# A change to a kernel

A Trainium2 kernel in raw Bass. Each change is traced through the code before it is run; then its result is given, and at the end why.

## The inputs

From the reference program:

~~~python
D_MODEL = 1024
BATCH = 1
SEQ = 1024
DEPTH = 1
CHUNK = 64
D_POOL = D_MODEL // 2
POOL_WINDOWS = (2, 4, 8, 16)
POOL_GROUPS = len(POOL_WINDOWS)
POOL_GC = D_POOL // POOL_GROUPS
D_MLSTM = D_MODEL // 2
N_HEADS = 4
HEAD_DIM = D_MLSTM // N_HEADS
CONV_K = 4
N_GROUPS = 4
EXPERTS_PER_GROUP = 8
N_EXPERTS = N_GROUPS * EXPERTS_PER_GROUP
TOP_K = 2
D_EXPERT = D_MODEL // 2
MOE_BLOCK = 128
EPS = 1e-6
SPLIT_SIZES = (D_POOL, D_MLSTM, D_MLSTM, D_MLSTM, D_MLSTM, N_HEADS, N_HEADS, D_MODEL, D_MODEL)
N_IN = sum(SPLIT_SIZES)
DEPTH_2 = 2
HEAD_DIM_2 = 64
BLOCK = 128
A_HEADS = 8
A_KV_HEADS = 2
A_WINDOW = 128
B_HEADS = 8
B_CONFIGS = ((128, 1), (512, 4), (2048, 16))
NUM_BUCKETS = 32
MAX_DISTANCE = 2048
C_HEADS = 16
C_Q_RANK = 256
C_KV_RANK = 128
C_NOPE = 64
C_ROPE = 32
C_V = 64
ROPE_THETA = 10000.0
A_WIDTH = A_HEADS * HEAD_DIM_2
A_KV_WIDTH = A_KV_HEADS * HEAD_DIM_2
B_WIDTH = B_HEADS * HEAD_DIM_2
AB_WIDTH = A_WIDTH + B_WIDTH
C_WIDTH = C_HEADS * C_V
def setup_inputs(seed=0):
    out = dict(first_inputs(seed))
    for name, value in second_inputs(seed + 1).items():
        if name != "x":
            out[name + "_2"] = value
    return out
def setup_inputs(seed=0):
    import zlib
    import numpy as np
    out = dict(_drawn_inputs(seed))
    spreads = {}
    factors = {'b_rg': 8.0,
     'b_re': 6.155,
     'norm_w_2': 8.0,
     'ab_sinks_2': 64.0,
     'c_q_norm_2': 8.0,
     'c_kv_norm_2': 8.0,
     'final_norm_2': 8.018}
    for name, (base, spread) in spreads.items():
        noise = np.random.default_rng([zlib.crc32(name.encode()), seed]).standard_normal(out[name].shape)
        drawn = base * np.exp(spread * noise) if base else spread * noise
        out[name] = __import__('jax').numpy.asarray(drawn.astype(out[name].dtype))
    for name, factor in factors.items():
        out[name] = (out[name] * factor).astype(out[name].dtype)
    return out
~~~

## The kernel

This version passes the check below. Parts that the changes do not touch are left out, as marked.

~~~python
import math
from contextlib import ExitStack
import numpy as np
import concourse.bass as bass
from concourse import mybir
ALU = mybir.AluOpType
ACT = mybir.ActivationFunctionType
AX = mybir.AxisListType
F32 = mybir.dt.float32
F32R = mybir.dt.float32r
I32 = mybir.dt.int32
P = 128
S = 1024
D = 1024
NT = S // P
KT = D // P
HALF = 512
# ... lines 18 to 35 left out
NEG = -1.0e30
# ... lines 37 to 59 left out
C_HEADS, C_QR, C_KVR, C_NOPE, C_ROPE, C_V = 16, 256, 128, 64, 32, 64
# ... lines 61 to 100 left out
    def sem(self, name):
        self.sems.append(self.nc.alloc_semaphore(f"{self.tag}_{name}"))
        return self.sems[-1]
class Chain:
    def __init__(self, engine, sem):
        self.engine, self.sem, self.n = engine, sem, 0
# ... lines 107 to 120 left out
        sc = Scope(nc, ctx, "const")
        filled, made = sc.sem("filled"), sc.sem("made")
# ... lines 123 to 150 left out
        sc = Scope(nc, ctx, "load")
# ... lines 152 to 156 left out
            def _(sp):
                for t in range(0, NT, 2):
                    sp.dma_start(K["X"][:, t, :], x[t * P:(t + 1) * P, :]).then_inc(loaded[t], 16)
            @block.scalar
            def _(act):
                for t in range(1, NT, 2):
                    act.dma_start(K["X"][:, t, :], x[t * P:(t + 1) * P, :]).then_inc(loaded[t], 16)
                for t in range(NT):
                    act.wait_ge(loaded[t], 16)
                    if t >= 2:
                        act.wait_ge(summed, t - 1)
                    square_sum(act, K, t, squares[:, t % 2, :], summed)
# ... lines 169 to 206 left out
    X, ps, ident = K["X"], K["ps"], K["ident"]
    with ExitStack() as ctx:
        sc = Scope(nc, ctx, tag)
# ... lines 210 to 216 left out
        units = [(half, k) for half in range(NH) for k in range(KT)]
        with nc.Block() as block:
            @block.sync
            def _(sp):
                sp.dma_start(gcol[:, :], g.rearrange("(k p) -> p k", p=P)).then_inc(g_loaded, 16)
            @block.scalar
            def _(act):
                act.wait_ge(var_ready, 1)
                act.activation(std[:, :], var[:, :], ACT.Sqrt).then_inc(std_ready, 1)
                act.wait_ge(rs_ready, 1)
                for t in range(1, NT, 2):
                    act.activation(h[:, t, :], X[:, t, :], ACT.Copy, scale=rs[:, t:t + 1]).then_inc(h_act, 1)
                act.wait_ge(g_loaded, 16)
                for u, (half, k) in enumerate(units):
                    act.wait_ge(turned, u + 1)
                    act.activation(halves[:, 0, k, half * HALF:(half + 1) * HALF], ps[:, u % 8, :], ACT.Copy,
                                   scale=gcol[:, k:k + 1]).then_inc(out_act, 1)
            @block.vector
            def _(dve):
                dve.tensor_scalar(var[:, :], K["ss"][:, :], 1.0 / D, EPS, ALU.mult, ALU.add).then_inc(var_ready, 1)
                dve.wait_ge(std_ready, 1)
                dve.reciprocal(rs[:, :], std[:, :]).then_inc(rs_ready, 1)
                dve.wait_ge(rs_ready, 1)
                dve.wait_ge(g_loaded, 16)
                for t in range(0, NT, 2):
                    dve.tensor_scalar(h[:, t, :], X[:, t, :], rs[:, t:t + 1], None, ALU.mult).then_inc(h_dve, 1)
                for u, (half, k) in enumerate(units):
                    dve.wait_ge(out_act, u + 1)
                    cols = slice(half * HALF, (half + 1) * HALF)
                    dve.scalar_tensor_tensor(out=halves[:, 1, k, cols], in0=ps[:, u % 8, :], scalar=gcol[:, k:k + 1],
                                             in1=halves[:, 0, k, cols].bitcast(F32), op0=ALU.mult, op1=ALU.subtract).then_inc(out_dve, 1)
            @block.tensor
            def _(pe):
                for u, (half, k) in enumerate(units):
                    tiles = (half + 1) * NT // NH
                    pe.wait_ge(h_dve, tiles // 2)
                    pe.wait_ge(h_act, tiles // 2)
                    if u >= 8:
                        pe.wait_ge(out_dve, u - 7)
                    for j in range(4):
                        mm = pe.transpose(ps[:, u % 8, j * P:(j + 1) * P], h[:, half * 4 + j, k * P:(k + 1) * P], ident[:, :])
                    mm.then_inc(turned, 1)
def mixer_projections(nc, K, M, h, w_in, b_if, conv_q, conv_k, w_pool, pool_scale, invcnt):
    ps = K["ps"]
# ... lines 261 to 264 left out
        sc = Scope(nc, ctx, "proj")
# ... lines 266 to 268 left out
        acc = nc.alloc_sbuf_tensor_at("proj_acc", [P, 2, PAD + S], F32, offset=M["y_at"] + 2 * (PAD + S) * 4)
# ... lines 270 to 283 left out
        consts, evac, made = sc.sem("consts"), sc.sem("evac"), sc.sem("made")
        conv_done, silu_done, pool_done, chain = sc.sem("conv_done"), sc.sem("silu_done"), sc.sem("pool_done"), sc.sem("chain")
        gate_dve, gate_act, rows = sc.sem("gate_dve"), sc.sem("gate_act"), sc.sem("rows")
# ... lines 287 to 307 left out
            def _(sp):
                for part in range(2):
                    sp.dma_start(wif_raw[:, :, 32 * part:32 * part + HEADS],
                                 tiled_rows(w_in[:, COL_I + part * HEADS:COL_I + (part + 1) * HEADS])).then_inc(wif_loaded, 16)
                for n, (kind, j, col) in enumerate(tiles):
                    if made_before(n):
                        sp.wait_ge(made, made_before(n))
                    sp.dma_start(w_raw[:, slot(n), 1, :, :], tiled_rows(w_in[:, col:col + P])).then_inc(loaded[slot(n)], 16)
# ... lines 316 to 539 left out
    ps, ident = K["ps"], K["ident"]
    qT, kT, v, G, RT, SP = M["qT"], M["kT"], M["v"], M["G"], M["RT"], M["SP"]
    SCALE = DH ** -0.5
    E = DH + 1
    with ExitStack() as ctx:
        sc = Scope(nc, ctx, "ml")
# ... lines 546 to 550 left out
        C, ex, pt, kw, inter, num = tiles
# ... lines 552 to 556 left out
        scores, gb, kt_done, e_ready, e_done, p_done, kw_done = [sc.sem(x) for x in
            ("scores", "gb", "kt_done", "e_ready", "e_done", "p_done", "kw_done")]
# ... lines 559 to 703 left out
    ps = K["ps"]
    with ExitStack() as ctx:
        sc = Scope(nc, ctx, "merge")
# ... lines 707 to 716 left out
            def _(sp):
                for n in range(2 * KT):
                    j, which = n // 2, n % 2
                    if n >= 3:
                        sp.wait_ge(W["split"], n - 2)
                    col = (COL_GA, COL_GB)[which] + j * P
                    sp.dma_start(raw[:, n % 3, :, :], tiled_rows(w_in[:, col:col + P])).then_inc(W["loaded"][n % 3], 16)
                    if which == 0:
                        if j >= 2:
                            sp.wait_ge(done, 8 * (j - 1))
                        for b, src in enumerate((w_br_a, w_br_b)):
                            sp.dma_start(wb[:, j % 2, b, :, :], tiled_rows(src[:, j * P:(j + 1) * P])).then_inc(loaded[j % 2], 16)
# ... lines 729 to 751 left out
            def _(act):
                for n in range(3):
                    high_weights(act, W, n)
                for j in range(KT):
                    for which in range(2):
                        n = 2 * j + which
                        for half in range(NH):
                            act.wait_ge(done, 4 * n + 2 * half + 1)
                            if j:
                                act.wait_ge(out_sem, 2 * (j - 1) + half + 1)
                            act.activation(sg[:, 2 * half + which, :], ps[:, 4 * half + which, :], ACT.Sigmoid).then_inc(sig, 1)
                        if n + 3 < 2 * KT:
                            high_weights(act, W, n + 3)
# ... lines 765 to 783 left out
def project_norm(nc, K, mT, w_out, x_dram, g, hT, h_dram, tag, room=None):
    X, ps = K["X"], K["ps"]
# ... lines 786 to 788 left out
        sc = Scope(nc, ctx, tag)
# ... lines 790 to 804 left out
            def _(sp):
                for p in range(2 * CHUNKS):
                    if p >= 2:
                        sp.wait_ge(w_split, p - 1)
                    n, kh = p // 2, p % 2
                    sp.dma_start(raw[:, p % 2, :, :], tiled_rows(w_out[kh * KH * P:(kh + 1) * KH * P, n * N:(n + 1) * N])).then_inc(loaded[p % 2], 16)
                sp.dma_start(N2["grow"][:, :], g.partition_broadcast(P)).then_inc(N2["g_loaded"], 16)
                for t in range(NT):
                    sp.wait_ge(N2["ready"], t + 1)
                    sp.dma_start(h_dram[t * P:(t + 1) * P, :], h[:, t % HELD, :]).then_inc(first_stored if t < NT - HELD else N2["stored"], 16)
                sp.wait_ge(N2["stored"], 16 * HELD)
# ... lines 816 to 881 left out
            def _(pe):
                for n in range(CHUNKS):
                    pe.wait_ge(w_split, 2 * n + 2)
                    for t in range(NT):
                        u = n * NT + t
                        if n == 0:
                            pe.wait_ge(m_split, t + 1)
                        if u >= BANKS:
                            pe.wait_ge(out_sem, u - BANKS + 1)
                        for k in range(KT):
                            mm = multiply_split(pe, ps[:, u % BANKS, 0:N], (m[:, 0, k, t * P:(t + 1) * P], m[:, 1, k, t * P:(t + 1) * P]),
                                                (w[:, n % 2, 0, k, :], w[:, n % 2, 1, k, :]), k == 0, k == KT - 1)
                        mm.then_inc(done, 1)
                        if n == CHUNKS - 1 and t >= 3:
                            norm_turn(pe, K, N2, t - 3, h, (6, 7))
                for t in range(NT - 3, NT):
                    norm_turn(pe, K, N2, t, h, (6, 7))
# ... lines 899 to 901 left out
        sc = Scope(nc, ctx, tag)
# ... lines 903 to 909 left out
            def _(sp):
                sp.dma_start(grow[:, :], g.partition_broadcast(P)).then_inc(g_loaded, 16)
                for t in range(NT):
                    sp.wait_ge(done, t + 1)
                    sp.dma_start(out[t * P:(t + 1) * P, :], X[:, t, :]).then_inc(stored, 16)
                sp.wait_ge(stored, 16 * NT)
            @block.scalar
            def _(act):
                act.wait_ge(var_ready, 1)
                act.activation(std[:, :], var[:, :], ACT.Sqrt).then_inc(std_ready, 1)
                for t in range(NT):
                    act.wait_ge(done, t + 1)
                    if t >= 2:
                        act.wait_ge(summed, t - 1)
                    square_sum(act, K, t, squares[:, t % 2, :], summed)
            @block.vector
            def _(dve):
                link = Chain(dve, chain)
                dve.tensor_scalar(var[:, :], K["ss"][:, :], 1.0 / D, EPS, ALU.mult, ALU.add).then_inc(var_ready, 1)
                dve.wait_ge(std_ready, 1)
                link(dve.reciprocal(rs[:, :], std[:, :]))
                dve.wait_ge(g_loaded, 16)
                for t in range(NT):
                    dve.scalar_tensor_tensor(out=X[:, t, :], in0=X[:, t, :], scalar=rs[:, t:t + 1], in1=grow[:, :],
                                             op0=ALU.mult, op1=ALU.mult).then_inc(done, 1)
def route_experts(nc, K, R, rows_T, wd_raw_at, h_dram, y_dram, w_rg, b_rg, w_re, b_re, w_gate, w_up, w_down):
    ps, ident = K["ps"], K["ident"]
# ... lines 937 to 939 left out
        sc = Scope(nc, ctx, "moe")
# ... lines 941 to 1151 left out
                pe.matmul(by_tile, K["ones"][:, :], passed[:, 0:NT, :].rearrange("p t e -> p (t e)"), start=False, stop=True)
# ... lines 1153 to 1399 left out
        sc = Scope(nc, ctx, "comb")
# ... lines 1401 to 1406 left out
            def _(sp):
                for t in range(NT):
                    for i in range(TOP_K):
                        at = i * S + t * P
                        sp.dma_start(ys[:, i, t, :], y_dram[at:at + P, :]).then_inc(got[t], 16)
            @block.scalar
            def _(act):
                for t in range(NT):
                    act.wait_ge(added, TOP_K * (t + 1))
                    if t >= 2:
                        act.wait_ge(summed, t - 1)
                    square_sum(act, K, t, squares[:, t % 2, :], summed)
            @block.vector
            def _(dve):
                for t in range(NT):
                    dve.wait_ge(got[t], 16 * TOP_K)
                    for i in range(TOP_K):
                        if i:
                            dve.wait_ge(added, TOP_K * t + i)
                        dve.scalar_tensor_tensor(out=X[:, t, :], in0=ys[:, i, t, :], scalar=R["gate"][:, i, t:t + 1], in1=X[:, t, :],
                                                 op0=ALU.mult, op1=ALU.add).then_inc(added, 1)
# ... lines 1428 to 1454 left out
    ps = K["ps"]
# ... lines 1456 to 1459 left out
        sc = Scope(nc, ctx, "abp")
# ... lines 1461 to 1466 left out
        made, evac = sc.sem("made"), sc.sem("evac")
        high_made, full_made = sc.sem("high_made"), sc.sem("full_made")
        tables_in, rb_ready, strips_made, strips, strips_out, ones_set = [sc.sem(n) for n in
            ("tables_in", "rb_ready", "strips_made", "strips", "strips_out", "ones_set")]
# ... lines 1471 to 1482 left out
        units = []
# ... lines 1484 to 1516 left out
            def _(sp):
                for n, (kind, i, col) in enumerate(tiles):
                    if n >= 3:
                        sp.wait_ge(W["split"], n - 2)
                    s = n % 3
                    if kind == "qa":
                        for j in range(2):
                            c0 = COL_QA + (i + 4 * j) * HD
                            sp.dma_start(raw[:, s, :, j * HD:(j + 1) * HD], tiled_rows(w_in[:, c0:c0 + HD])).then_inc(W["loaded"][s], 16)
                    else:
                        sp.dma_start(raw[:, s, :, :], tiled_rows(w_in[:, col:col + P])).then_inc(W["loaded"][s], 16)
# ... lines 1528 to 1660 left out
    n, kh = p // 2, p % 2
# ... lines 1662 to 1687 left out
        cols = slice(t * P, (t + 1) * P)
# ... lines 1689 to 1706 left out
def add_out(dve, K, O, N=None):
    X, ps = K["X"], K["ps"]
# ... lines 1709 to 1716 left out
        cols = slice(n * OUT_N, (n + 1) * OUT_N)
# ... lines 1718 to 1737 left out
def ab_attention(nc, K, va, va_at, oT, oT_at, vb_dram, G_dram, parts, den_dram, sinks, w_out, x_dram):
    ps, ident = K["ps"], K["ident"]
    HEADS_ALL = A_HEADS + B_HEADS
    RING, SUMS = 4, 3
    with ExitStack() as ctx:
        sc = Scope(nc, ctx, "att")
        kx, qx = [nc.alloc_sbuf_tensor_at(f"att_{n}", [P, RING, S], F32, offset=K["X_at"] + i * RING * S * 4) for i, n in enumerate(("kx", "qx"))]
        cp = sc.sb("cp", [P, 2, S])
# ... lines 1746 to 1766 left out
        rc = nc.alloc_sbuf_tensor_at("att_rc", [P, S], F32, offset=K["sel_at"])
# ... lines 1768 to 1770 left out
        sk_loaded, sk_ready, antis, ones_set, sel_set, sel_ready = [sc.sem(n) for n in
            ("sk_loaded", "sk_ready", "antis", "ones_set", "sel_set", "sel_ready")]
# ... lines 1773 to 1780 left out
        s_made, add_done, e_done, v_made, copied_out, den_out, den_in, inverted, inv_out, inv_in, scaled, pooled = [sc.sem(n) for n in
            ("s_made", "add_done", "e_done", "v_made", "copied_out", "den_out", "den_in", "inverted", "inv_out", "inv_in", "scaled", "pooled")]
# ... lines 1783 to 1835 left out
        for H in range(HEADS_ALL):
# ... lines 1837 to 1843 left out
        NG = len(groups)
# ... lines 1845 to 1852 left out
        for G, H0, H1, skip in ((1, 0, 8, EARLY), (2, 8, 12, 0)):
# ... lines 1854 to 1857 left out
        COPY_LAG, INVERT_LAG, SCALE_LAG = 3, 6, 8
        copy_at = {last_of[H] + COPY_LAG: H for H in range(HEADS_ALL)}
        invert_at = {last_of[H] + INVERT_LAG: H for H in range(HEADS_ALL)}
        scale_at = {last_of[H] + SCALE_LAG: H for H in range(HEADS_ALL)}
        END = NG + SCALE_LAG
# ... lines 1863 to 1903 left out
        with nc.Block() as block:
            @block.sync
            def _(sp):
                def reversed_strips(j):
# ... lines 1908 to 1911 left out
                    base = G_dram[h:h + nh, c, x0:x0 + 1]
                    src = bass.AP(tensor=base.tensor, offset=base.offset, ap=[[1, P], [len(DILATIONS) * BAND, nh], [1, HALF // nh]])
                    sp.dma_start(rev[:, j % 4, :].rearrange("p (h j) -> p h j", h=nh), src).then_inc(rev_loaded[j % 4], 16)
                def tiles(e):
# ... lines 1916 to 1919 left out
                    qt, qh = q_place(H)
                    kt, kh = k_place(H)
                    sp.dma_start(kx[0:HD, s, :], parts[part_of(kt, c), 1, kh * HD:(kh + 1) * HD, :]).then_inc(ring_loaded[s], 16)
                    sp.dma_start(qx[0:HD, s, :], parts[part_of(qt, BY_PARITY if H >= A_HEADS and c == 0 else c), 1, qh * HD:(qh + 1) * HD, :]).then_inc(ring_loaded[s], 16)
                def shift_row(e):
                    H, c = entries[e]
                    G, first = (0, 0) if H < A_HEADS else (1, A_HEADS) if H < A_HEADS + 4 else (2, A_HEADS + 4)
# ... lines 1927 to 1932 left out
                rows = vb_dram.rearrange("(n p) c -> p n c", p=P)
# ... lines 1934 to 2003 left out
            def _(pool):
                pool.memset(anti[:, :], 0.0).then_inc(antis, 1)
                pool.wait_ge(antis, 1)
                pool.affine_select(out=anti[:, :], in_=anti[:, :], compare_op=ALU.not_equal, fill=1.0, base=1 - P,
                                   pattern=[[1, P]], channel_multiplier=1).then_inc(antis, 1)
# ... lines 2009 to 2019 left out
                for odd in range(2):
                    half = sel.rearrange("p (i o) n -> p i o n", o=2)[:, :, odd, (1 - odd) * HD:(2 - odd) * HD]
                    pool.affine_select(out=half, in_=half, compare_op=ALU.not_equal, fill=1.0, base=-odd,
                                       pattern=[[-2, 4], [0, HD]], channel_multiplier=1).then_inc(sel_set, 1)
# ... lines 2024 to 2032 left out
                for g in range(END + 1):
                    if g in scale_at:
                        H = scale_at[g]
                        rows = slice((H % 2) * HD, (H % 2 + 1) * HD)
# ... lines 2037 to 2045 left out
            def _(pe):
# ... lines 2047 to 2080 left out
                def scores(g):
                    H, first, last, units = groups[g]
# ... lines 2083 to 2099 left out
                def values(g):
                    H, first, last, units = groups[g]
                    odd = H % 2
                    acc = 2 * (H % 2)
# ... lines 2104 to 2120 left out
                    for (c, r, n, w), off in zip(units, offs):
# ... lines 2122 to 2128 left out
                        if c == 2:
                            pieces = [(ps[:, acc + r % 2, :].rearrange("p (t x) -> p x t", x=4)[:, r // 2, :], p)]
                        elif c == 1:
                            pieces = [(ps[:, acc + r % 2, :].rearrange("p (m x) -> p x m", x=2)[:, r // 2, n * P:n * P + w], p)]
                        elif H >= A_HEADS:
                            pieces = [(ps[:, acc + j, n * P // 2:(n * P + w) // 2], p[:, j * w // 2:(j + 1) * w // 2]) for j in range(2)]
                        elif w == 2 * P and n % 4 < 3:
                            pieces = [(ps[:, acc + n // 4, (n % 4) * P:(n % 4 + 2) * P], p)]
                        else:
                            pieces = [(ps[:, acc + (n + j) // 4, ((n + j) % 4) * P:((n + j) % 4 + 1) * P], p[:, j * P:(j + 1) * P]) for j in range(w // P)]
# ... lines 2139 to 2166 left out
            def _(act):
# ... lines 2168 to 2181 left out
                for g in range(NG + COPY_LAG):
# ... lines 2183 to 2198 left out
                    if g in copy_at:
# ... lines 2200 to 2203 left out
                        acc = 2 * (H % 2)
# ... lines 2205 to 2211 left out
            def _(dve):
                def rows_item(n):
# ... lines 2214 to 2220 left out
                    base = 32 * G
# ... lines 2222 to 2270 left out
                def add(g):
                    H, first, last, units = groups[g]
# ... lines 2273 to 2321 left out
def gate_latents(nc, K, C, h, oT, w_in, q_norm, kv_norm, positions, inv_freq, x_dram):
    ps, ident = K["ps"], K["ident"]
    with ExitStack() as ctx:
        sc = Scope(nc, ctx, "lat")
# ... lines 2326 to 2336 left out
        loaded, made, copied, summed, var_ready, std_ready, ang_ready, tables, scaled, roped, turned, chain, out_act, out_dve = [sc.sem(n) for n in
# ... lines 2338 to 2506 left out
def latent_queries(nc, K, C, w_qb):
    ps, ident = K["ps"], K["ident"]
# ... lines 2509 to 2511 left out
        sc = Scope(nc, ctx, "lq")
# ... lines 2513 to 2520 left out
        rope_loaded, spread, c_made, c_split, w_made, w_split, made, act_done, dve_done, roped, rope_out = [sc.sem(n) for n in
            ("rope_loaded", "spread", "c_made", "c_split", "w_made", "w_split", "made", "act_done", "dve_done", "roped", "rope_out")]
        units = [("v", t) for t in range(4)] + [("nope", 0), ("nope", 1), ("table", 0), ("table", 1)]
# ... lines 2524 to 2539 left out
            def _(sp):
                for i in range(2):
                    for k in range(QR_T):
                        sp.dma_start(nope_raw[:, k, 4 * i:4 * i + 4, :].rearrange("p j (a x) -> p (j a) x", a=2), heads[:, k, 8 * i:8 * i + 8, 0:C_NOPE]).then_inc(nope_loaded[i], 16)
                    if i == 0:
                        for k in range(QR_T):
                            sp.dma_start(rope_raw[:, k, :, :].rearrange("p j (a x) -> p (j a) x", a=4), heads[:, k, :, C_NOPE:C_QK]).then_inc(rope_loaded, 16)
                for a in range(C_HEADS // 4):
                    sp.wait_ge(roped, a + 1)
                    for j in range(4):
                        sp.dma_start(q[C_NOPE:C_QK, 4 * a + j, :], both[j * C_ROPE:(j + 1) * C_ROPE, 0, :]).then_inc(rope_out, 16)
                sp.wait_ge(rope_out, 16 * C_HEADS)
            @block.gpsimd
            def _(pool):
                cos = C["cos"][:, :, :].rearrange("p t (a x) -> p t a x", a=1).to_broadcast([P, NT, P // ROPE_HALF, ROPE_HALF])
                sin = C["sin"][:, :, :].rearrange("p t (a x) -> p t a x", a=1).to_broadcast([P, NT, P // C_ROPE, ROPE_HALF])
                turned = wide[:, 1, :, :].rearrange("p t (a b x) -> p t a b x", b=2, x=ROPE_HALF)
                pool.tensor_copy(wide[:, 0, :, :].rearrange("p t (a x) -> p t a x", x=ROPE_HALF), cos).then_inc(spread, 1)
                pool.tensor_scalar(turned[:, :, :, 0, :], sin, -1.0, None, ALU.mult).then_inc(spread, 1)
                pool.tensor_copy(turned[:, :, :, 1, :], sin).then_inc(spread, 1)
# ... lines 2560 to 2650 left out
def latent_attention(nc, K, C, oT, oT_at, den_dram, w_out, x_dram, gain, out_dram):
    ps, ident = K["ps"], K["ident"]
    RING, SUMS, LAG = 3, 4, 2
    E = C_QK + 1
    with ExitStack() as ctx:
        sc = Scope(nc, ctx, "lattn")
        kh, kl = sc.sb("kh", [P, RING, S], F32R), sc.sb("kl", [P, RING, S], F32R)
        qh = sc.sb("qh", [P, RING, S], F32R)
        q, ql = C["q"], nc.alloc_sbuf_tensor_at("lattn_ql", [C_QK, C_HEADS, S], F32R, offset=C["q_at"])
# ... lines 2660 to 2673 stand in the diff
        plan = [[(0, 1, HALF)], [(0, 0, HALF)], [(1, 1, HALF)], [(1, 0, 3 * P)], [(2, 1, HALF)], [(2, 0, 2 * P), (3, 0, 2 * P)], [(3, 1, HALF)],
                [(4, 1, HALF)], [(5, 1, 3 * P)], [(6, 1, 2 * P), (7, 1, 2 * P)]]
        NGH = len(plan)
        NG = NGH * C_HEADS
        last_of = [NGH * h + NGH - 1 for h in range(C_HEADS)]
        items = [(0, what) for what in ("k0", "k1", 0, 1, 2, 3, 4, 5, 6, 7, "row")]
        AHEAD = len(items)
        for h in range(1, C_HEADS):
            items += [(h, "k0"), (h, "k1"), (h, 0), (h, 1)] + ([(h - 1, "row")] if h > 1 else []) + [(h, i) for i in range(2, NT)]
        items.append((C_HEADS - 1, "row"))
        def number(h, what):
            return items.index((h, what))
        step_items = [[] for g in range(NG + 1)]
        for h in range(1, C_HEADS):
            first = (0, 5)[h - 1] if h < 3 else NGH * (h - 2) + 1
            step_items[first] += [number(h, "k0"), number(h, "k1")]
            if h > 1:
                step_items[first + (2 if h < 3 else 3)].append(number(h - 1, "row"))
            for i in range(NT):
                step_items[first + (1 + i // 2 if h < 3 else max(2, 1 + i))].append(number(h, i))
        step_items[NGH * (C_HEADS - 2) + 4].append(number(C_HEADS - 1, "row"))
# ... lines 2695 to 2701 stand in the diff
        END = NG + SCALE_LAG
        FREE = NGH * 10 + 2
        out_loads_at = {FREE + 3 * p: p for p in range(4)}
        out_weights_at = {FREE + 4 + 3 * p: p for p in range(4)}
        KEYS_END = NGH * (C_HEADS - 2) + 3
        out_rows_at = {FREE + 16: 0, KEYS_END: 1, KEYS_END + 1: 2, KEYS_END + 3: 3, KEYS_END + 5: 4, KEYS_END + 7: 5, last_of[13] + SCALE_LAG + 4: 6}
        row_bytes = S * 4
        O = output_projection(nc, sc, oT_at, [C["kT_at"], C["ckvT_at"], C["wkv_at"], C["wkv_at"] + row_bytes] + [C["q_at"] + h * row_bytes for h in range(10, 14)],
                              C["q_at"], [C["q_at"] + 2 * row_bytes, C["q_at"] + 6 * row_bytes])
        N = row_norm(sc, nc.alloc_sbuf_tensor_at("lattn_grow", [P, D], F32, offset=C["q_at"] + 14 * row_bytes))
# ... lines 2712 to 2716 left out
        def ring_free(engine, h):
            if h >= RING:
                engine.wait_ge(s_made, NGH * (h - RING + 1))
        def pieces(units):
            out, off = [], 0
            for b, half, n in units:
# ... lines 2723 to 2729 stand in the diff
                    h = items[n][0]
                    sp.wait_ge(taken, n + 1)
                    ring_free(sp, h)
                    sp.dma_start(qh[C_QK:E, h % RING, :].bitcast(F32).rearrange("a (i t) -> a i t", t=P), nm[:, h % 2, :].bitcast(F32)).then_inc(row_loaded[h % RING], 16)
                row_load(number(0, "row"))
                for g in range(END):
                    if g in out_loads_at:
                        sp.wait_ge(s_made, NGH * 10)
                        load_out_weights(sp, O, w_out, out_loads_at[g])
                    for n in step_items[g] if g < NG else ():
                        if items[n][1] == "row":
                            row_load(n)
                    if g - COPY_LAG in last_of:
                        H = last_of.index(g - COPY_LAG)
                        b = C_V if H % 2 == 0 else 0
                        sp.wait_ge(copied_out, H + 1)
                        sp.dma_start(den_dram[0, H:H + 1, :], cp[b:b + 1, H % 2, :]).then_inc(den_out, 16)
# ... lines 2747 to 2754 left out
                    if g - INVERT_LAG - 1 in last_of:
                        H = last_of.index(g - INVERT_LAG - 1)
                        a = (H % 2) * C_V
                        sp.wait_ge(inv_out, 16 * (H + 1))
                        if H >= 2:
                            sp.wait_ge(scaled, H - 1)
                        sp.dma_start(rc[a:a + C_V, :], den_dram[1, H, :].partition_broadcast(C_V)).then_inc(inv_in, 16)
                sp.wait_ge(v_made, NG)
                for t in range(NT):
                    sp.dma_start(K["X"][:, t, :], x_dram[t * P:(t + 1) * P, :]).then_inc(O["x_loaded"], 16)
                for p in range(4, 2 * OUT_CHUNKS):
                    load_out_weights(sp, O, w_out, p)
                sp.dma_start(N["grow"][:, :], gain.partition_broadcast(P)).then_inc(N["g_loaded"], 16)
                for t in range(NT):
# ... lines 2769 to 2784 stand in the diff
                    h, what = items[n]
                    if slot_free(n) > 0:
                        pe.wait_ge(taken, slot_free(n))
                    if what in ("k0", "k1"):
                        half = int(what[1])
                        pe.matmul(bank_of(what)[0:C_NOPE, :], C["wkv"][:, h * (C_NOPE + C_V):h * (C_NOPE + C_V) + C_NOPE],
                                  C["ckvT"][:, half * HALF:(half + 1) * HALF], start=True, stop=True).then_inc(made, 1)
                    elif what == "row":
                        pe.wait_ge(mx_ready, h + 1)
                        pe.transpose(ps[0:NT, 6, 0:P], mxf[:, h % 2, :], ident[:, :]).then_inc(made, 1)
                    else:
                        if what == 0:
                            pe.wait_ge(rope_high, min(h + 1, RING))
                            pe.wait_ge(k_high, 2 * h + 2)
                            pe.wait_ge(q_high, h + 1)
                        w = (what + 1) * P
                        for c in range(0, w, HALF):
                            c1 = min(w, c + HALF)
                            mm = pe.matmul(bank_of(what)[:, c:c1], qh[0:C_QK, h % RING, what * P:w], kh[0:C_QK, h % RING, c:c1], start=True, stop=True)
                        mm.then_inc(made, 1)
                def scores(g):
                    h, r = g // NGH, g // NGH % RING
                    if g % NGH == 0:
# ... lines 2808 to 2823 stand in the diff
                def values(g):
                    h, j = g // NGH, g % NGH
                    acc = 2 * (h % 2)
                    if g == 0:
# ... lines 2828 to 2834 stand in the diff
                        mm = pe.matmul(ps[0:C_V + 1, acc + half, q0 + skip - half * HALF:HALF], v, pT[:, g % SUMS, off + skip:off + n],
                                       start=(b == 0), stop=(j == NGH - 1 and b == 7 or b == 3 and half == 0), skip_group_check=True)
                    mm.then_inc(v_made, 1)
                for n in range(AHEAD):
                    item(n)
                for g in range(NG + LAG):
                    if g < NG:
                        scores(g)
                        for n in step_items[g]:
# ... lines 2844 to 2849 left out
            def _(act):
                def item(n):
# ... lines 2852 to 2857 left out
                    act.activation(kh[0:C_NOPE, h % RING, half * HALF:(half + 1) * HALF], bank_of(what)[0:C_NOPE, :], ACT.Copy).then_inc(k_high, 1)
                    if half:
                        act.activation(qh[0:C_QK, h % RING, :], q[:, h, :], ACT.Copy).then_inc(q_high, 1)
                def rope(r):
                    act.activation(kh[C_NOPE:C_QK, r, :], C["kT"][C_NOPE:C_QK, 0, :], ACT.Copy).then_inc(rope_high, 1)
                rope(0)
                item(0)
                item(1)
                for r in range(1, RING):
                    rope(r)
                for g in range(NG + COPY_LAG):
                    if g < NG:
                        total = pieces(plan[g % NGH])[1]
                        act.wait_ge(s_made, g + 1)
                        if g >= SUMS:
                            act.wait_ge(v_made, g - SUMS + 1)
                        act.activation(pT[:, g % SUMS, 0:total], ps[:, 4 + g % 2, 0:total], ACT.Exp, scale=C_SCALE).then_inc(e_done, 1)
                        for n in step_items[g]:
                            item(n)
                    if g in out_weights_at:
                        high_out_weights(act, O, out_weights_at[g])
                    if g in out_rows_at:
                        k = out_rows_at[g]
                        act.wait_ge(pooled, 2 * k + 2)
                        if k < 1:
                            act.wait_ge(rope_ready, 2 * RING)
                        elif k < 4:
                            act.wait_ge(made, number(C_HEADS - 1, "k1") + 1)
                        else:
                            act.wait_ge(s_made, NGH * 14)
                        high_out_rows(act, O, oT, k)
                    if g in copy_at:
                        H = copy_at[g]
                        act.wait_ge(v_made, last_of[H] + 1)
                        if H >= 2:
                            act.wait_ge(pooled, H - 1)
                            act.wait_ge(den_out, 16 * (H - 1))
                        acc = 2 * (H % 2)
# ... lines 2896 to 2914 left out
            def _(dve):
                def item(n):
                    h, what = items[n]
                    if what in ("k0", "k1"):
# ... lines 2919 to 2922 left out
                        if half:
                            dve.wait_ge(q_high, h + 1)
                            low_part(dve, ql[:, h, :], q[:, h, :], qh[0:C_QK, h % RING, :]).then_inc(q_split, 1)
                        return
                    dve.wait_ge(made, n + 1)
                    if what == "row":
                        if h >= 2:
                            dve.wait_ge(row_loaded[(h - 2) % RING], 16 * ((h - 2) // RING + 1))
                        dve.tensor_scalar(nm[:, h % 2, :], ps[0:NT, 6, 0:P], -1.0, None, ALU.mult).then_inc(taken, 1)
                        return
                    if what == 0 and h:
                        dve.wait_ge(mx_ready, h)
# ... lines 2935 to 2937 left out
                        dve.tensor_reduce(mxr[:, what:what + 1], src[:, 0:w], AX.X, ALU.max)
                    dve.wait_ge(taken, n)
                    dve.tensor_tensor_reduce(junk[:, :], src[:, w:w + P], K["neg_after"][:, :], 1.0, NEG, ALU.add, ALU.max, mxd[:, what:what + 1]).then_inc(taken, 1)
                    if what == NT - 1:
                        dve.wait_ge(taken, n + 1)
# ... lines 2943 to 2959 stand in the diff
                    rope(r)
                for g in range(END):
                    if g < NG:
                        for n in step_items[g]:
                            item(n)
                    if g in invert_at:
# ... lines 2966 to 2971 stand in the diff
                        low_out_rows(dve, O, oT, out_rows_at[g])
                low_out_rows(dve, O, oT, KT - 1)
                add_out(dve, K, O, N)
def build(nc, A, out, invcnt, onehot, inv_freq):
    with ExitStack() as ctx:
        def sb(name, shape, dt=F32):
            return ctx.enter_context(nc.sbuf_tensor(name, shape, dt))
        ctx.enter_context(nc.allow_non_contiguous_dma(reason="gains and taps of one element a partition"))
        x_at = aligned(nc.sbuf_base)
        K = {
            "X_at": x_at, "X": sb("X", [P, NT, D]), "earlier": sb("earlier", [P, P]), "ss": sb("ss", [P, NT]), "ident": sb("ident", [P, P]), "ones": sb("ones", [P, P]),
            "neg_after": sb("neg_after", [P, P]), "neg_before": sb("neg_before", [P, P]),
            "sel_at": aligned(nc.sbuf_base), "sel_neg": sb("sel_neg", [HEADS, HEADS, P]), "sel_one": sb("sel_one", [HEADS, HEADS, P]),
            "ps": ctx.enter_context(nc.psum_tensor("ps", [P, 8, HALF], F32)),
# ... lines 2986 to 2990 left out
        with ExitStack() as mctx:
            h = mctx.enter_context(nc.sbuf_tensor("mix_h", [P, 2, KT, S], F32R))
            norm_transpose(nc, K, A["g_mix"][0], "n1", halves=h)
            def msb(name, shape, dt=F32):
                return mctx.enter_context(nc.sbuf_tensor("mix_" + name, shape, dt))
            M = {"y_at": aligned(nc.sbuf_base), "g_head_dram": A["g_head"][0]}
            span = msb("yT", [P, 4 * (PAD + S)])
            M.update({"yT": span[:, 0:4 * S].rearrange("p (g s) -> p g s", s=S), "hmT": msb("hmT", [P, HEADS, S]), "ghead": msb("ghead", [P, HEADS])})
            with ExitStack() as ictx:
                def isb(name, shape, dt=F32):
                    return ictx.enter_context(nc.sbuf_tensor("mixin_" + name, shape, dt))
# ... lines 3002 to 3013 left out
        with ExitStack() as ectx:
            def esb(name, shape, dt=F32):
                return ectx.enter_context(nc.sbuf_tensor("routed_" + name, shape, dt))
# ... lines 3017 to 3020 left out
            with nc.sbuf_tensor("moe_wd_room", [P, 3, FT, D], F32) as room:
# ... lines 3022 to 3028 left out
        with ExitStack() as actx:
            vb_dram = nc.dram_tensor("vb_rows", [S, B_WIDTH], F32).ap()
            G_dram = nc.dram_tensor("bias_strips", [A_HEADS + B_HEADS, len(DILATIONS), BAND], F32).ap()
            oT_at = aligned(nc.sbuf_base)
            oT = actx.enter_context(nc.sbuf_tensor("ab_oT", [P, KT, S], F32))
# ... lines 3034 to 3037 left out
            with nc.sbuf_tensor("ab_h", [P, 2, KT, S], F32R) as h:
# ... lines 3039 to 3041 left out
        with ExitStack() as cctx:
# ... lines 3043 to 3045 left out
            oT = cctx.enter_context(nc.sbuf_tensor("c_oT", [P, KT, S], F32))
            with ExitStack() as qctx:
                def qsb(name, shape):
                    return qctx.enter_context(nc.sbuf_tensor("c_" + name, shape, F32))
# ... lines 3050 to 3086 left out
~~~

## The check

Each version is built for the chip and then run in the instruction-level simulator with its race detector on. The run must end, and the outputs must be finite and agree with the reference within bounds. A version can fail by a data race, a semaphore race, a deadlock, NaN or inf, wrong values, a read of memory that it has not written, or a refusal by the build. The simulator fills memory that was never written with NaN and refuses most reads of bytes that still belong to an earlier tile.

## Change 1, to the kernel above

~~~diff
--- before.py
+++ after.py
@@ -2660,14 +2660,12 @@
         pT = sc.sb("pT", [P, SUMS, HALF])
         cp = nc.alloc_sbuf_tensor_at("lattn_cp", [P, 2, S], F32, offset=C["cqT_at"])
         rc = nc.alloc_sbuf_tensor_at("lattn_rc", [P, S], F32, offset=K["sel_at"])
-        mask = nc.alloc_sbuf_tensor_at("lattn_mask", [P, 3 * P], F32R, offset=C["kT_at"] + S * 4)
-        identity = nc.alloc_sbuf_tensor_at("lattn_identity", [P, P], F32R, offset=C["kT_at"] + S * 4 + 3 * P * 4)
         rt = sc.sb("rt", [P, 2, NT])
         junk = K["neg_before"]
         mxd, mxr, mxf = sc.sb("mxd", [P, NT]), sc.sb("mxr", [P, NT]), sc.sb("mxf", [P, 2, NT])
         nm = nc.alloc_sbuf_tensor_at("lattn_nm", [NT, 2, P], F32R, offset=C["cos_at"])
-        rope_high, rope_ready, ones_set, mask_made, first_max, made, taken, k_high, q_high, q_split, mx_ready = [sc.sem(n) for n in
-            ("rope_high", "rope_ready", "ones_set", "mask_made", "first_max", "made", "taken", "k_high", "q_high", "q_split", "mx_ready")]
+        rope_high, rope_ready, ones_set, masked, first_max, made, taken, k_high, q_high, q_split, mx_ready = [sc.sem(n) for n in
+            ("rope_high", "rope_ready", "ones_set", "masked", "first_max", "made", "taken", "k_high", "q_high", "q_split", "mx_ready")]
         row_loaded = [sc.sem(f"row_loaded{i}") for i in range(RING)]
         s_made, e_done, v_made, copied_out, den_out, den_in, inverted, inv_out, inv_in, scaled, pooled = [sc.sem(n) for n in
             ("s_made", "e_done", "v_made", "copied_out", "den_out", "den_in", "inverted", "inv_out", "inv_in", "scaled", "pooled")]
@@ -2695,7 +2693,7 @@
         for g in range(NG):
             step_items[g].sort()
         row_step = {n: g for g in range(NG) for n in step_items[g] if items[n][1] == "row"}
-        COPY_LAG, INVERT_LAG, SCALE_LAG = 3, 6, 8
+        COPY_LAG, INVERT_LAG, SCALE_LAG = 3, 6, 10
         copy_at = {last_of[h] + COPY_LAG: h for h in range(C_HEADS)}
         invert_at = {last_of[h] + INVERT_LAG: h for h in range(C_HEADS)}
         scale_at = {last_of[h] + SCALE_LAG: h for h in range(C_HEADS)}
@@ -2723,7 +2721,18 @@
                 out.append((b, half, (half + 1) * HALF - n, n, off))
                 off += n
             return out, off
+        diagonal = [[(b, off + max(0, b * P - q0)) for b, half, q0, n, off in pieces(units)[0] if b // 4 == half] for units in plan]
+        def masks_until(g):
+            return NT * (g // NGH) + sum(len(d) for d in diagonal[:g % NGH + 1])
         with nc.Block() as block:
+            @block.gpsimd
+            def _(pool):
+                for g in range(NG):
+                    if diagonal[g % NGH]:
+                        pool.wait_ge(e_done, g + 1)
+                    for b, first in diagonal[g % NGH]:
+                        block_p = pT[:, g % SUMS, first:first + P]
+                        pool.affine_select(out=block_p, in_=block_p, compare_op=ALU.is_ge, fill=0.0, base=0, pattern=[[1, P]], channel_multiplier=-1).then_inc(masked, 1)
             @block.sync
             def _(sp):
                 def row_load(n):
@@ -2769,16 +2778,6 @@
                     sp.wait_ge(N["ready"], t + 1)
                     sp.dma_start(out_dram[t * P:(t + 1) * P, :], K["X"][:, t, :]).then_inc(N["stored"], 16)
                 sp.wait_ge(N["stored"], 16 * NT)
-            @block.gpsimd
-            def _(pool):
-                for g in range(END + 1):
-                    if g in scale_at:
-                        H = scale_at[g]
-                        rows = slice((H % 2) * C_V, (H % 2 + 1) * C_V)
-                        pool.wait_ge(inv_in, 16 * (H + 1))
-                        pool.tensor_tensor(cp[rows, H % 2, :], cp[rows, H % 2, :], rc[rows, :], ALU.mult).then_inc(scaled, 1)
-                        pool.wait_ge(scaled, H + 1)
-                        pool.tensor_tensor(oT[rows, H // 2, :], oT[rows, H // 2, :], cp[rows, H % 2, :], ALU.mult).then_inc(pooled, 1)
             @block.tensor
             def _(pe):
                 def item(n):
@@ -2808,16 +2807,11 @@
                         pe.wait_ge(row_loaded[r], 16 * (h // RING + 1))
                         pe.wait_ge(q_split, h + 1)
                         pe.wait_ge(rope_ready, 2 * min(h + 1, RING))
-                    if g == 0:
-                        pe.wait_ge(mask_made, 4)
                     if g >= 2:
                         pe.wait_ge(e_done, g - 1)
                     for b, half, q0, n, off in pieces(plan[g % NGH])[0]:
                         keys, cols, out = slice(b * P, (b + 1) * P), slice(q0, q0 + n), ps[:, 4 + g % 2, off:off + n]
-                        if b // 4 == half:
-                            seen = 0 if q0 < b * P else P
-                            pe.matmul(ps[:, 4 + g % 2, off:off + 2 * P], identity[:, :], mask[:, seen:seen + 2 * P], start=True, stop=False, skip_group_check=True)
-                        pe.matmul(out, kh[0:E, r, keys], qh[0:E, r, cols], start=b // 4 != half, stop=False, skip_group_check=True)
+                        pe.matmul(out, kh[0:E, r, keys], qh[0:E, r, cols], start=True, stop=False, skip_group_check=True)
                         pe.matmul(out, kh[0:C_QK, r, keys], ql[0:C_QK, h, cols], start=False, stop=False, skip_group_check=True)
                         mm = pe.matmul(out, kl[0:C_QK, r, keys], qh[0:C_QK, r, cols], start=False, stop=True, skip_group_check=True)
                     mm.then_inc(s_made, 1)
@@ -2828,7 +2822,10 @@
                         pe.wait_ge(ones_set, 1)
                     if j == 0 and h >= 2:
                         pe.wait_ge(copied_out, h - 1)
-                    pe.wait_ge(e_done, g + 1)
+                    if diagonal[j]:
+                        pe.wait_ge(masked, masks_until(g))
+                    else:
+                        pe.wait_ge(e_done, g + 1)
                     for b, half, q0, n, off in pieces(plan[j])[0]:
                         v = C["v"][:, b, h, :]
                         skip = max(0, b * P - q0)
@@ -2943,17 +2940,12 @@
                         dve.tensor_tensor(mxf[:, h % 2, :], mxd[:, :], mxr[:, :], ALU.max).then_inc(mx_ready, 1)
                 dve.memset(mxr[:, 0:1], NEG).then_inc(first_max, 1)
                 dve.memset(C["v"][:, :, :, C_V:C_V + 1], 1.0).then_inc(ones_set, 1)
-                dve.tensor_scalar(mask[:, 0:P], K["ones"][:, :], NEG, None, ALU.mult).then_inc(mask_made, 1)
-                dve.tensor_copy(mask[:, P:2 * P], K["neg_before"][:, :]).then_inc(mask_made, 1)
-                dve.memset(mask[:, 2 * P:3 * P].bitcast(F32), 0.0).then_inc(mask_made, 1)
-                dve.tensor_copy(identity[:, :], ident[:, :]).then_inc(mask_made, 1)
                 def rope(r):
                     dve.wait_ge(rope_high, r + 1)
                     low_part(dve, kl[C_NOPE:C_QK, r, :], C["kT"][C_NOPE:C_QK, 0, :], kh[C_NOPE:C_QK, r, :]).then_inc(rope_ready, 1)
                     ones = K["ones"][C_QK:E, :].rearrange("p (a n) -> p a n", a=1).to_broadcast([1, NT, P])
                     dve.tensor_copy(kh[C_QK:E, r, :].rearrange("p (a n) -> p a n", n=P), ones).then_inc(rope_ready, 1)
                 dve.wait_ge(first_max, 1)
-                dve.wait_ge(mask_made, 4)
                 for n in range(AHEAD):
                     item(n)
                 for r in range(RING):
@@ -2966,6 +2958,13 @@
                         H = invert_at[g]
                         dve.wait_ge(den_in, 16 * (H + 1))
                         dve.reciprocal(rt[:, H % 2, :], rt[:, H % 2, :]).then_inc(inverted, 1)
+                    if g in scale_at:
+                        H = scale_at[g]
+                        rows = slice((H % 2) * C_V, (H % 2 + 1) * C_V)
+                        dve.wait_ge(inv_in, 16 * (H + 1))
+                        dve.tensor_tensor(cp[rows, H % 2, :], cp[rows, H % 2, :], rc[rows, :], ALU.mult).then_inc(scaled, 1)
+                        dve.wait_ge(scaled, H + 1)
+                        dve.tensor_tensor(oT[rows, H // 2, :], oT[rows, H // 2, :], cp[rows, H % 2, :], ALU.mult).then_inc(pooled, 1)
                     if g in out_weights_at:
                         low_out_weights(dve, O, out_weights_at[g])
                     if g in out_rows_at:
~~~

### Trace

1. Hunks in order.
 - Allocation: `mask` and `identity` leave; semaphore `mask_made` becomes `masked`.
 - `SCALE_LAG` goes from 8 to 10, moving `scale_at`, `END` and the last `out_rows_at` key.
 - New `diagonal` and `masks_until`, and a Pool loop of `affine_select` on `pT` after `e_done`.
 - The old Pool block (two `tensor_tensor` per head on `cp`, `rc`, `oT`; `scaled`, `pooled`) leaves.
 - PE `scores`: the `mask_made` wait and the mask matmul into bank `4 + g % 2` leave; `start=True` always.
 - PE `values`: waits `masked` in diagonal groups, otherwise `e_done`.
 - DVE: four mask builders and their wait leave; the per-head scaling arrives.

2. Are the counts right? `q0 = (half+1)*512 - n`. The diagonal lists over the ten plan entries hold 0, 1, 0, 1, 0, 2, 0, 1, 1, 2 entries, sum 8 = `NT`.
 - g=1: block 0 at offset 0, `masks_until(1)=1`.
 - g=5: block 2 has q0=256, offset 0; block 3 has q0=256, offset 256+128=384; the target is 4.
 - g=9: block 6 at 0, block 7 at 384; target 8.
 - g=75: 8*7+4=60. g=159: 8*15+8=128, Pool's final count.
 No target exceeds what Pool posts.

3. Is the triangle the right way round? `out` has keys on partitions and queries on columns. The predicate `j - p >= 0` keeps queries at or after the key and fills 0 elsewhere. For block 3 and block 7 the first 128 columns lie wholly before the key, and `off + skip:off + n` leaves them out of the value matmul. The surviving probabilities are those of causal attention.

4. Ordering on `pT`, slots g % 4. ACT writes slot 1 at g=1 and posts `e_done` 2; Pool waits for 2, selects, posts `masked` 1; PE waits for 1 and posts `v_made`. ACT reuses slot 1 at g=5 after `v_made >= 2`. The PE wait also covers the unmasked columns of that group, because Pool issued its instruction only after ACT's completion. The two selects of g=5 touch columns 0:128 and 384:512, which are disjoint. Pool touches SBUF only, with an in-place fp32 form also used for `sel`. No open race here.

5. PSUM flags. Old diagonal units started with the mask matmul; now the first score matmul starts. At g=5, unit 3's `start=True` clears the bank's bits after unit 2's three matmuls are issued. The Trainium skill's PSUM page says the clear touches bits, not data, and PE writes land in issue order, so unit 2's finished sums remain.

6. Scaling moved to DVE: deadlock? Head 0 scales at step 19; SP sends its `inv_in` at step 16, after DVE's reciprocal at step 15. SP's row loads up to step 16 need only DVE items of steps up to 16. Head 15: `last_of` is 159, scale step 169, `END`=170, so `range(END)` includes it. ACT's copy of head 2 at step 32 needs `pooled >= 1`, given at DVE step 19. `out_rows_at`: k=0 at 118 needs 2, k=5 at 150 needs 12 (head 11 scales at 129), k=6 at 153 needs 14 (head 13 scales at 149). These dependencies all point backward in steps.

7. Removed and carried waits. Old Pool waited for `inv_in` and `scaled`; both stand in the DVE text. `scaled >= H + 1` separates the `cp` write from its read on the same engine, as the DVE needs. For even heads `cp` rows 0..63 are scaled while row 64 holds the denominator; odd heads use 64..127 and row 0. SP's reload of `rc` still waits `scaled >= H - 1`. The inputs of each `tensor_tensor` start on the same partition. The body of `low_out_rows` is left out, so its own wait cannot be read.

8. Removed mask builders. `mask` has no remaining printed reader, and `neg_before` as `junk` had been protected by `mask_made`; without the copy from it no reader needs protecting. `first_max` remains.

9. What does ACT now exponentiate? `ACT.Exp` with `scale=C_SCALE` runs over `ps[:, 4 + g % 2, 0:total]`. Before, future keys carried -1e30 and gave 0. The subtraction row comes from `nm`, built from `mxr` over columns 0:w and `mxd` over the diagonal block plus `neg_after`: a maximum over causal keys only. For query 0 it is s(0,0) alone. A future key j now yields exp(C_SCALE * (s(0,j) - s(0,0))), with no upper bound at 1.

10. How large can that be? fp32 exp overflows above about 88. `c_q_norm_2` and `c_kv_norm_2` are multiplied by 8, so the nope part of a score grows by 64. Under weights that preserve variance, q and k entries are near 8, 96 products sum to about 64*9.8, and a scale near 1/9.8 leaves logits with spread near 64. Differences then have spread near 90, and early queries face hundreds of future keys. Exceeding 88 is practically certain there. With much smaller weights the spread would be a few units and nothing overflows; the weight draws are not printed.

11. Does the select erase it? For diagonal triangles an inf is replaced by 0 before PE reads, so the output would stay finite. The two 128-column prefixes of blocks 3 and 7 are never selected, but never read either. The inf still appears as ACT's result. The removed mask also covered those unread prefixes (`seen = 0` selects the full NEG block), which matters only for keeping the Exp finite. A non-finite value on the way is therefore the exposed place, if the simulator objects to it.

12. Weighing: counters, slots, lags and triangle direction hold. The fault met first is Exp over unmasked future scores with a causal-only maximum, already in head 0's first diagonal groups, given norms enlarged eightfold. The forecast is inf on the way; the remaining chance of a pass rests on small weights or on a check that sees only outputs, where the select hides it.

Verdict before the run: it produces NaN or inf (chance of passing: 36 in 100).

### Result

The version produced NaN or inf.

~~~text
NonfiniteError: dt.float32@ps_set+2560:[[4096, 128], [1, 512]]_acted has 25 nonfinite elements, 0.03814697265625%
~~~

## Trying a fix

Step 9 found it. `ps_set+2560` is bank 5, hence an odd group; 25 of 128 by 512 Exp results overflow. A repair must bound diagonal scores before Exp. Raising the subtracted maximum instead could underflow every causal term, so DVE clips the bank, unread prefixes included.

~~~diff
--- before.py
+++ after.py
@@ -2665,6 +2665,6 @@
         mxd, mxr, mxf = sc.sb("mxd", [P, NT]), sc.sb("mxr", [P, NT]), sc.sb("mxf", [P, 2, NT])
         nm = nc.alloc_sbuf_tensor_at("lattn_nm", [NT, 2, P], F32R, offset=C["cos_at"])
-        rope_high, rope_ready, ones_set, masked, first_max, made, taken, k_high, q_high, q_split, mx_ready = [sc.sem(n) for n in
-            ("rope_high", "rope_ready", "ones_set", "masked", "first_max", "made", "taken", "k_high", "q_high", "q_split", "mx_ready")]
+        rope_high, rope_ready, ones_set, masked, clipped, first_max, made, taken, k_high, q_high, q_split, mx_ready = [sc.sem(n) for n in
+            ("rope_high", "rope_ready", "ones_set", "masked", "clipped", "first_max", "made", "taken", "k_high", "q_high", "q_split", "mx_ready")]
         row_loaded = [sc.sem(f"row_loaded{i}") for i in range(RING)]
         s_made, e_done, v_made, copied_out, den_out, den_in, inverted, inv_out, inv_in, scaled, pooled = [sc.sem(n) for n in
@@ -2725,4 +2725,6 @@
         def masks_until(g):
             return NT * (g // NGH) + sum(len(d) for d in diagonal[:g % NGH + 1])
+        def clips_until(g):
+            return sum(1 for i in range(g + 1) if diagonal[i % NGH])
         with nc.Block() as block:
             @block.gpsimd
@@ -2867,4 +2869,6 @@
                         total = pieces(plan[g % NGH])[1]
                         act.wait_ge(s_made, g + 1)
+                        if diagonal[g % NGH]:
+                            act.wait_ge(clipped, clips_until(g))
                         if g >= SUMS:
                             act.wait_ge(v_made, g - SUMS + 1)
@@ -2953,4 +2957,8 @@
                 for g in range(END):
                     if g < NG:
+                        if diagonal[g % NGH]:
+                            total = pieces(plan[g % NGH])[1]
+                            dve.wait_ge(s_made, g + 1)
+                            dve.tensor_scalar(ps[:, 4 + g % 2, 0:total], ps[:, 4 + g % 2, 0:total], 60.0 / C_SCALE, None, ALU.min).then_inc(clipped, 1)
                         for n in step_items[g]:
                             item(n)
~~~

Exp now gets at most 60 after scaling, so it stays finite, while causal scores lie near or below zero and keep their values; Pool still zeroes the triangle. DVE clips group g before the items of its step, and `scores(g)` needs only earlier steps, so no printed cycle closes. ACT waits for all six clips a head. The risks are left-out waits and a fault in the moved scaling that the inf hid; a pass is likelier. Chance of passing: 77 in 100.

The patched version passed the check.

The pass confirms that bounding the scores of the diagonal groups before Exp cures the fault for the check, with Pool's select and the scaling on DVE kept. It gives up some freedom: in six groups a head Exp now waits for a DVE pass over PSUM. By the code the scores that the clip lowers are those whose Exp the select zeroes or the value matmul skips, so it makes the intermediate values finite for the check and leaves the outputs as they were. The cap of 60 was not tested against other caps, and the patched version was not run on a chip. The other groups hold causal keys only, so no further place needs the clip.

## Why change 1 failed

The rule that decides the case is the one the message shows: the check refuses a non-finite activation result, even where no output would read it. Before the change the mask matmul had put `NEG` on future keys in PSUM, the prefixes of blocks 3 and 7 included, so their Exp gave 0. By the code, Pool's select replaces the triangles and the value matmul skips the prefixes.

On a chip. Only the checker objects to this; by the code and the pages no harm to the result on a chip follows (not run).

The trace in hindsight. Steps 9 and 11 decided it, and the result settles step 11's doubt: the simulator checks intermediate activation results, so the later select does not help.

Step 10 is false in "early queries face hundreds of future keys": query 0 is computed against 127 future keys, and the worst queries, 256 and 768, against 127 + 128 = 255. Its spread "near 90" was a guess about weights that are not printed. The count of 25 neither confirms nor refutes it, since only the first queries subtract a maximum over few causal keys.

Step 12's "already in head 0's first diagonal groups" stays unproved, because the message names neither head nor group. The pass of the patched version bears out the counts, the triangle and the scaling moved to DVE, all of which it keeps, as far as the check tests them.

To carry over. When causal masking moves from before an exponential to after it, check whether the subtracted maximum covers the future keys; if it covers causal keys only, the exponential itself can overflow even though every bad value is later discarded.
